# A change to a kernel

A Trainium2 kernel in Tile. Each change is traced through the code before it is run; then its result is given, and at the end why.

## The inputs

From the reference program:

~~~python
D_MODEL = 2048
BATCH = 1
SEQ = 256
DEPTH = 1
N_DIFF_HEADS = 8
DIFF_QK_DIM = 64
DIFF_V_DIM = 2 * DIFF_QK_DIM
N_DSA_HEADS = 8
DSA_HEAD_DIM = 128
N_IDX_HEADS = 16
IDX_DIM = 64
INDEX_TOPK = 256
D_FF = ((8 * D_MODEL // 3 + 255) // 256) * 256
ROPE_THETA = 500000.0
ROPE_FRACTION = 4
Q_BLOCK = 128
ADA_CHUNKS = 6
RMS_EPS = 1e-6
DIFF_Q = N_DIFF_HEADS * 2 * DIFF_QK_DIM
DIFF_K = N_DIFF_HEADS * 2 * DIFF_QK_DIM
DIFF_V = N_DIFF_HEADS * DIFF_V_DIM
DSA_Q = N_DSA_HEADS * DSA_HEAD_DIM
DSA_K = DSA_HEAD_DIM
DSA_V = DSA_HEAD_DIM
IDX_Q = N_IDX_HEADS * IDX_DIM
IDX_K = IDX_DIM
IDX_W = N_IDX_HEADS
PROJ_SIZES = (DIFF_Q, DIFF_K, DIFF_V, DSA_Q, DSA_K, DSA_V, IDX_Q, IDX_K, IDX_W)
PROJ_TOTAL = sum(PROJ_SIZES)
MIX_WIDTH = DIFF_V + N_DSA_HEADS * DSA_HEAD_DIM
N_HEADS = 16
QK_NOPE_DIM = 128
ROPE_DIM = 64
V_HEAD_DIM = 128
Q_LORA_RANK = 512
KV_LORA_RANK = 512
MLA_WIDTH = N_HEADS * V_HEAD_DIM
CONV_WIDTH = D_MODEL
CONV_K = 3
ROPE_THETA_2 = 10000.0
BLOCK_Q = 128
def setup_inputs(seed=0):
    out = dict(first_inputs(seed))
    for name, value in second_inputs(seed + 1).items():
        if name != "x":
            out[name + "_2"] = value
    return out
def setup_inputs(seed=0):
    import zlib
    import numpy as np
    out = dict(_drawn_inputs(seed))
    spreads = {}
    factors = {'lambda_q1': 8.0, 'q_a_norm_g_2': 8.0, 'kv_a_norm_g_2': 8.0, 'post_norm_g_2': 4.022}
    for name, (base, spread) in spreads.items():
        noise = np.random.default_rng([zlib.crc32(name.encode()), seed]).standard_normal(out[name].shape)
        drawn = base * np.exp(spread * noise) if base else spread * noise
        out[name] = __import__('jax').numpy.asarray(drawn.astype(out[name].dtype))
    for name, factor in factors.items():
        out[name] = (out[name] * factor).astype(out[name].dtype)
    return out
~~~

## The kernel

This version passes the check below. Parts that the changes do not touch are left out, as marked.

~~~python
import math
from collections import deque
from contextlib import ExitStack
import concourse.bass as bass
import concourse.tile as tile
from concourse import mybir
from concourse._compat import with_exitstack
F32 = mybir.dt.float32
R32 = mybir.dt.float32r
BF = mybir.dt.bfloat16
I32 = mybir.dt.int32
AF = mybir.ActivationFunctionType
OP = mybir.AluOpType
AX = mybir.AxisListType
P = 128
D = 2048
EPS = 1e-6
NEG = -1.0e30
TWO_PI = 2.0 * math.pi
MAGIC = 12582912.0
CW1 = 6.28125
CW2 = 0.0019350051879882812
CW3 = 3.0199159819e-07
PI_LO = 3.1415925
N_RAW = 4
N_SPLIT = 4
# ... lines 27 to 33 stand in the diff
class Handle:
    def __init__(self):
        self.done = False
@with_exitstack
def kernel_body(ctx: ExitStack, tc: tile.TileContext, a, freq, out):
    nc = tc.nc
    ctx.enter_context(nc.allow_low_precision("operands split exactly into two parts"))
    cst = ctx.enter_context(tc.tile_pool(name="cst", bufs=1))
    bigp = ctx.enter_context(tc.tile_pool(name="big", bufs=1))
    rawp = ctx.enter_context(tc.tile_pool(name="raw", bufs=N_RAW))
    whp = ctx.enter_context(tc.tile_pool(name="wh", bufs=N_SPLIT))
    wlp = ctx.enter_context(tc.tile_pool(name="wl", bufs=N_SPLIT))
    wk = ctx.enter_context(tc.tile_pool(name="wk", bufs=4))
# ... lines 47 to 51 left out
    V, A, G = nc.vector, nc.scalar, nc.gpsimd
# ... lines 53 to 66 left out
    slots = deque(range(14))
    slot_of = {}
    def big(name, shape=(P, 8, 256), dt=F32):
        i = slots.popleft()
        t = bigp.tile(list(shape), dt, name=name, tag=f"b{i}")
        slot_of[name] = i
        return t
    def free(*names):
        for n in names:
            slots.append(slot_of.pop(n))
    def wtile(shape=(P, 512), dt=F32, tag="w", bufs=4, name="w"):
        return wk.tile(list(shape), dt, name=name, tag=tag, bufs=bufs)
    def hold(name="hold"):
        return wtile(tag="hold", bufs=2, name=name)
# ... lines 81 to 92 left out
    def tp_bank():
        if state["ada_free"]:
            state["flip"] = (state["flip"] + 1) % 3
            if state["flip"] == 0:
                return psx.tile([P, 512], F32, name="tpb", tag="ada")
# ... lines 98 to 110 left out
    def spawn(gen, name=None):
        h = Handle()
        if name is not None:
            H[name] = h
        e = [gen, clock["t"], h]
        if step_gen(e):
            bg.append(e)
        return h
# ... lines 119 to 129 left out
    def require(names, where):
        t0 = clock["t"]
        while not all(x in H and H[x].done for x in names):
            assert bg, (names, where)
            tick(True)
        if clock["t"] > t0:
            LOG.append((round(clock["t"] - t0, 1), names, where))
    def flush():
        while bg:
            tick(True)
# ... lines 140 to 149 stand in the diff
            while k < len(self.kcs):
                item = {"kind": "w", "grp": self, "kcs": self.kcs[k:k + 4]}
                for j in range(k, min(k + 4, len(self.kcs)), 2):
# ... lines 153 to 165 stand in the diff
                u["last"] = i
                for t in ts:
                    last[t] = i
            return [{"kind": "mm", "unit": u, "ts": ts, "ends": [t for t in ts if last[t] == i],
                     "fin": u["last"] == i} for i, (u, ts) in enumerate(seq)]
    def run(steps):
        items, units, seen = [], [], set()
        for s in steps:
            if s["kind"] == "mm":
                u = s["unit"]
                if id(u) not in seen:
                    seen.add(id(u))
                    u["idx"] = len(units)
                    units.append(u)
                    if "pos" not in u["item"]:
                        u["item"]["pos"] = len(items)
                        u["item"]["left"] = 0
                        items.append(u["item"])
                    u["item"]["left"] += 1
            elif s["kind"] == "ada":
                s["item"]["pos"] = len(items)
                s["item"]["left"] = 1
                items.append(s["item"])
        pos = {"dma": 0, "split": 0}
        unit_done = [False] * len(units)
        first_open = 0
        def pump_dma():
            while pos["dma"] < len(items):
                i = pos["dma"]
                if i >= N_RAW and items[i - N_RAW]["left"]:
                    return
                it = items[i]
                it["tile"] = rawp.tile([P, 2048], F32, name="raw", tag="raw")
# ... lines 199 to 205 stand in the diff
                else:
                    it["load"](it["tile"])
                pos["dma"] += 1
        def pump_split(cur):
            while pos["split"] < len(units):
                i = pos["split"]
                if i > cur + LOOK or i - N_SPLIT >= first_open:
                    return
                u = units[i]
                if u["item"]["pos"] >= pos["dma"]:
                    return
                g = u["grp"]
                m = len(u["kcs"])
                src = u["item"]["view"][:, u["off"]:u["off"] + m, :]
                wh = whp.tile([P, 2, 512], R32, name="wh", tag="wh")
                wl = wlp.tile([P, 2, 512], R32, name="wl", tag="wl")
                u["wh"], u["wl"] = wh, wl
                A.activation(wh[:, :m, :g.n], src, AF.Copy)
                V.tensor_sub(wl[:, :m, :g.n], src, wh[:, :m, :g.n])
                u["item"]["left"] -= 1
# ... lines 226 to 232 stand in the diff
                continue
# ... lines 234 to 242 stand in the diff
            g = u["grp"]
            if g.need is not None:
                require([x for t in ts for x in g.need(u["kcs"], t)], g.name)
            while pos["split"] <= u["idx"]:
                n0 = pos["split"]
                pump_dma()
                pump_split(u["idx"])
                assert pos["split"] > n0, g.name
            for i, kc in enumerate(u["kcs"]):
                for t in ts:
                    if t not in g.ps:
                        g.ps[t] = mm_bank()
                    hi, lo = g.lhs(kc, t)
                    o = g.ps[t][:, :g.n]
                    fs, ls = kc == g.kcs[0], kc == g.kcs[-1]
                    mi = T.matmul(o, hi, u["wh"][:, i, :g.n], start=fs, stop=False)
                    if fs and t == 0:
                        MARK.append((g.name, mi.ins.name))
                    T.matmul(o, hi, u["wl"][:, i, :g.n], start=False, stop=False)
                    T.matmul(o, lo, u["wh"][:, i, :g.n], start=False, stop=ls)
                if i + 1 < len(u["kcs"]):
                    tick()
            if s["fin"]:
                unit_done[u["idx"]] = True
                while first_open < len(units) and unit_done[first_open]:
                    first_open += 1
            pump_split(u["idx"])
            for t in s["ends"]:
                spawn(g.post(t, g.ps[t][:, :g.n]), f"{g.name}.{t}")
            tick()
    def merge(xs, ys, frac=1.0):
        res, j = [], 0
        nx = max(1, int(frac * len([x for x in xs if x["kind"] == "mm"])))
        i = 0
        for x in xs:
            res.append(x)
            if x["kind"] == "mm":
                i += 1
                while j < len(ys) and (j + 1) * nx <= i * len(ys) + 0:
                    res.append(ys[j])
# ... lines 283 to 285 left out
    def call(fn):
        return {"kind": "call", "fn": fn}
# ... lines 288 to 295 left out
    v1 = wtile(tag="P", bufs=3, name="v1")
# ... lines 297 to 305 left out
    x_t = []
    for t in range(2):
        xt = big(f"x{t}", (P, D))
# ... lines 309 to 311 left out
        x_t.append(xt)
# ... lines 313 to 317 left out
    V.tensor_scalar(negi, ident, NEG, None, op0=OP.mult)
# ... lines 319 to 356 left out
    def tables():
        v2 = wtile(tag="P", bufs=3, name="v2")[:, :P]
# ... lines 359 to 367 left out
        V.tensor_scalar(gdiff, col2[:, 8:9], 0.8, None, op0=OP.mult)
        for i, nm in enumerate(("positions", "positions_2")):
            G.dma_start(pos[:, 2 * i:2 * i + 2], a[nm].rearrange("o (t p) -> p (o t)", p=P),
# ... lines 371 to 381 left out
        for t in range(2):
            V.tensor_scalar(ang_[:, t * NF:t * NF + 24], fr[:, 0:24], posf[:, t:t + 1], None, op0=OP.mult)
            V.tensor_scalar(ang_[:, t * NF + 24:(t + 1) * NF], fr[:, 24:NF], posf[:, 2 + t:3 + t], None,
                            op0=OP.mult)
        yield 4
        for nm, quarter in (("sin", 0.0), ("cos", 0.25)):
            V.tensor_scalar(kk, ang, 1.0 / TWO_PI, quarter, op0=OP.mult, op1=OP.add)
            V.tensor_scalar(kk, kk, MAGIC, None, op0=OP.add)
            V.tensor_scalar(kk, kk, MAGIC, None, op0=OP.subtract)
            V.scalar_tensor_tensor(red, kk, -CW1, ang, op0=OP.mult, op1=OP.add)
# ... lines 392 to 398 left out
        for rot, (o, h, f) in ROPE.items():
# ... lines 400 to 402 left out
            V.tensor_scalar(rsin[:, :, o:o + h], sv, -1.0, None, op0=OP.mult)
# ... lines 404 to 406 left out
        for i, nm in enumerate(("lambda_q1", "lambda_q2", "lambda_k1", "lambda_k2")):
            ap = a[nm]
# ... lines 409 to 416 left out
        V.tensor_scalar(nlam, nlam, 0.2, None, op0=OP.subtract)
    def rstd_of(ssq, n, width, name="rstd"):
        k = ssq.shape[1]
        v = small(k, name + "v")
        V.tensor_scalar(v, ssq, 1.0 / width, EPS, op0=OP.mult, op1=OP.add)
# ... lines 422 to 426 left out
        V.tensor_reduce(r, s4, axis=AX.X, op=OP.add)
# ... lines 428 to 440 left out
    def mk_pair(name):
        return ([big(f"{name}h0", dt=R32), big(f"{name}h1", dt=R32)],
                [big(f"{name}l0", dt=R32), big(f"{name}l1", dt=R32)])
    def free_pair(name):
        free(f"{name}h0", f"{name}h1", f"{name}l0", f"{name}l1")
    def put_quad(pair, q, t, src, scale=None):
# ... lines 447 to 450 left out
        if scale is None:
            A.activation(h, src, AF.Copy)
            V.tensor_sub(l, src, h)
        else:
            A.activation(h, src, AF.Copy, scale=scale)
            V.scalar_tensor_tensor(l, src, scale, h, op0=OP.mult, op1=OP.subtract)
    def ada_item(load, use, after=lambda: None):
        return {"kind": "ada", "item": {"kind": "ada", "load": load, "use": use}, "after": after}
# ... lines 459 to 461 left out
    hid = {}
# ... lines 463 to 466 left out
    def ada_chunk(ci):
        k0, nk = CH[ci]
        w = nk * P
        per = 1024 // w
        st = {}
        def mk(i):
            def load(tl):
                v = tl.rearrange("p (s c n) -> p s c n", s=2, n=w)
                for s in range(2):
                    nc.sync.dma_start(v[:, s], w_ada[i * per * P:(i + 1) * per * P,
                                                     s * D + k0 * P:s * D + k0 * P + w]
                                      .rearrange("(c p) n -> p c n", p=P))
            def use(tl):
                if i == 0:
                    st["ps"] = psx.tile([P, 512], F32, name="ada", tag="ada")
                v = tl.rearrange("p (s c n) -> p s c n", s=2, n=w)
                for c in range(per):
                    kc = i * per + c
                    for s in range(2):
                        r = 32 * (s + 2 * (c % 2))
                        T.matmul(st["ps"][r:r + 32, :w], crep[:, kc, :], v[:, s, c, :],
                                 start=kc < 2, stop=kc >= 14, tile_position=(0, r),
                                 skip_group_check=True)
            def after():
                if (i + 1) * per == 16:
                    spawn(ada_chunk_fin(ci, st["ps"]), f"h{ci}")
            return ada_item(load, use, after)
        return [mk(i) for i in range(16 // per)]
    def ada_chunk_fin(ci, ps):
        k0, nk = CH[ci]
        w = nk * P
        sb = wtile(name="adasb")
        A.activation(sb[:, :w], ps[:, :w], AF.Copy)
        yield 3.0
        pb = quad_transpose(sb[:, :w])
# ... lines 502 to 509 left out
        for kc in range(k0, k0 + nk, 2):
            tl, j = nT[kc // 8], kc % 8
            for d in range(2):
                V.tensor_scalar(tl[:, j + d, :], tl[:, j + d, :], Acol[:, kc + d:kc + d + 1],
                                tcol[:, kc + d:kc + d + 1], op0=OP.mult, op1=OP.add)
            h = hid["hi"][kc // 8][:, j:j + 2, :]
            A.activation(h, tl[:, j:j + 2, :], AF.Copy)
            V.tensor_sub(hid["lo"][kc // 8][:, j:j + 2, :], tl[:, j:j + 2, :], h)
            yield 0
        if ci == 4:
            free("nT0", "nT1")
    def ada_full(which, fin):
        st = {}
        def mk(kc):
            def load(tl):
                nc.sync.dma_start(tl, w_ada[kc * P:(kc + 1) * P, which * D:(which + 1) * D])
            def use(tl):
                if kc == 0:
                    st["ps"] = psx.tile([P, 512], F32, name="ada", tag="ada")
# ... lines 529 to 532 left out
            def after():
                if kc == 15:
                    spawn(fin(st["ps"]), f"ada{which}")
            return ada_item(load, use, after)
        return [mk(kc) for kc in range(16)]
    def col_fin(dst, boff, scale_g=None):
        def gen(ps):
            sb = wtile(name="adasb")
            A.activation(sb, ps, AF.Copy)
            yield 5.0
            pb = quad_transpose(sb)
            d = dst.rearrange("p (j b) -> p b j", b=4)
            V.tensor_copy(d, pb[:, :, 0:P:32])
            V.tensor_add(dst, dst, col1[:, boff:boff + 16])
            if scale_g is not None:
                V.scalar_tensor_tensor(dst, dst, 1.0, col1[:, scale_g:scale_g + 16], op0=OP.add,
                                       op1=OP.mult)
# ... lines 550 to 564 stand in the diff
            for j in range(4):
                pb = tp_bank()
                T.matmul(pb, ident[:, 32 * j:32 * j + 1].to_broadcast([P, P]), br, start=True, stop=True)
# ... lines 568 to 586 stand in the diff
            V.tensor_scalar(xs, xs, r, None, op0=OP.mult)
            pb = quad_transpose(xs)
            d = nT[q // 2][:, 4 * (q % 2):4 * (q % 2) + 4, t * P:(t + 1) * P]
            if q % 4 == 3:
# ... lines 591 to 597 stand in the diff
        for t in range(2):
            acc[nm, t] = big(f"acc{nm}{t}", (P, D))
    def acc_ap(c0, n, t):
        return acc["ABC"[c0 // D], t][:, c0 % D:c0 % D + n]
    w_in = a["w_in"][0]
    def post_acc(c0, n, first):
        def post(t, ps):
            d = acc_ap(c0, n, t)
            if first:
                A.activation(d, ps, AF.Copy)
            elif t == 0:
                V.tensor_add(d, ps, d)
            else:
                w = wtile(name="pa")
                A.activation(w[:, :n], ps, AF.Copy)
# ... lines 613 to 620 left out
    def chunk_of(kc):
        return [i for i, (k0, nk) in enumerate(CH) if k0 <= kc < k0 + nk][0]
    def win_groups(cols, kcs, first, tag):
        s = []
        for c0, n in cols:
            g = Grp(f"win{c0}_{tag}", w_in, c0, n, kcs, lhs1, post_acc(c0, n, first),
                    need=lambda ks, t: [f"h{chunk_of(k)}" for k in ks])
# ... lines 628 to 630 left out
    def idx_gen():
        iqT = big("iqT")
        misc = hid["misc"]
        for t in range(2):
            rope(acc["C", t][:, 256:1344].rearrange("p (n d) -> p n d", d=64)[:, :, 0:16], 16, t)
            V.tensor_scalar(iws[:, t, :], acc["C", t][:, 1344:1360], 1.0 / 32.0, None, op0=OP.mult)
# ... lines 637 to 642 left out
            A.activation(zk[0:64, 0, t * P:(t + 1) * P], pb[0:64, :P], AF.Copy)
            A.activation(zk[64:128, 1, t * P:(t + 1) * P], pb[64:128, :P], AF.Copy)
            yield 2.0
            for q in range(2):
                pb = quad_transpose(acc["C", t][:, 256 + 512 * q:768 + 512 * q])
                A.activation(iqT[:, 4 * q:4 * q + 4, t * P:(t + 1) * P], pb, AF.Copy)
                yield 2.0
        I = misc[:, 256:768].rearrange("p (t k) -> p t k", t=2)
        live = {}
# ... lines 652 to 661 left out
            r = wtile(tag="P", bufs=3, name="rel")
            A.activation(r[:, :2 * nk], live[it][:, :2 * nk], AF.Relu)
            live[it] = r
        def s2(it):
            t, p = it
            nk = P * (t + 1)
            r = live.pop(it)
            d = I[:, t, :nk]
            for j in range(2):
                w = iws[:, t, 2 * p + j:2 * p + j + 1]
                x = r[:, j * nk:(j + 1) * nk]
                if p == 0 and j == 0:
                    V.tensor_scalar(d, x, w, None, op0=OP.mult)
                else:
                    V.scalar_tensor_tensor(d, x, w, d, op0=OP.mult, op1=OP.add)
        yield from pipe([(t, p) for t in range(2) for p in range(8)], [s0, s1, s2], [0.0, 0.8, 1.6], 2.0)
        free("iqT")
        M = hid["M01"]
        for t in range(2):
            d = I[:, t, t * P:(t + 1) * P]
            V.scalar_tensor_tensor(d, caus, -3.0e38, d, op0=OP.mult, op1=OP.add)
# ... lines 683 to 693 left out
    def softmax_stage(b, nk, scale, name):
        b3 = b[:, :2 * nk].rearrange("p (j k) -> p j k", j=2)
        nm = small(2, "nm")
        V.tensor_reduce(nm, b3, axis=AX.X, op=OP.max, negate=True)
        V.tensor_scalar(nm, nm, scale, None, op0=OP.mult)
        pt = wtile(tag="P", bufs=3, name=name)
        p3 = pt[:, :2 * nk].rearrange("p (j k) -> p j k", j=2)
        sm = small(2, "sums")
        for j in range(2):
            A.activation(p3[:, j, :], b3[:, j, :], AF.Exp, bias=nm[:, j:j + 1], scale=scale,
                         accum_out=sm[:, j:j + 1])
        return p3, sm
    def dsa_prep():
        sqT = big("sqT")
        hid["sqT"] = sqT
        misc = hid["misc"]
        for t in range(2):
# ... lines 711 to 713 left out
            for q in range(2):
                pb = quad_transpose(acc["B", t][:, 1024 + 512 * q:1536 + 512 * q])
                A.activation(sqT[:, 4 * q:4 * q + 4, t * P:(t + 1) * P], pb, AF.Copy)
                yield 2.5
            pb = quad_transpose(acc["C", t][:, 0:P])
            A.activation(misc[:, t * P:(t + 1) * P], pb[:, 0, :], AF.Copy)
            yield 2.5
    def dsa_gen():
# ... lines 722 to 724 left out
        mh, ml = big("mh1", dt=R32), big("ml1", dt=R32)
        hid["mh1"], hid["ml1"] = mh, ml
        scale = P ** -0.5
        live = {}
# ... lines 729 to 742 left out
        def sC(it):
# ... lines 744 to 746 left out
            for j in range(2):
                V.tensor_scalar(p3[:, j, :], p3[:, j, :], r[:, j:j + 1], None, op0=OP.mult)
        def sD(it):
            t, p = it
            p3, _ = live.pop(it)
            pb = tp_bank()
            if p % 2 == 0:
                live["PT"] = [wtile(tag="PT", bufs=2, name="pt") for _ in range(t + 1)]
# ... lines 755 to 758 left out
            for kt in range(t + 1):
                A.activation(live["PT"][kt][:, (p % 2) * 256:(p % 2) * 256 + 256],
                             pb[:, 2 * kt * P:2 * (kt + 1) * P], AF.Copy)
        def sE(it):
# ... lines 763 to 771 left out
            A.activation(h, pb3, AF.Copy)
            V.tensor_sub(ml[:, 4 * q:4 * q + 4, t * P:(t + 1) * P], pb3, h)
        yield from pipe([(t, p) for t in range(2) for p in range(4)], [sA, sB, sC, sD, sE],
                        [0.0, 0.8, 3.4, 7.5, 10.6], 3.2)
        free("sqT", "misc", "accC0", "accC1")
    def diff_gen():
        while not done("dsa"):
            yield POLL
        kTz = [big("kTz0", (P, 4, 2, 256)), big("kTz1", (P, 4, 2, 256))]
        dqT = big("dqT")
# ... lines 782 to 788 left out
        for t in range(2):
            for q in range(2):
                pb = quad_transpose(acc["A", t][:, 1024 + 512 * q:1536 + 512 * q])
                A.activation(kTz[q][0:64, :, 0, t * P:(t + 1) * P], pb[0:64], AF.Copy)
# ... lines 793 to 795 left out
                A.activation(dqT[:, 4 * q:4 * q + 4, t * P:(t + 1) * P], pb, AF.Copy)
                yield 2.5
        free("accA0", "accA1")
# ... lines 799 to 802 left out
        mh, ml = big("mh0", dt=R32), big("ml0", dt=R32)
        hid["mh0"], hid["ml0"] = mh, ml
        scale = 64 ** -0.5
        live = {}
# ... lines 807 to 819 left out
        def sC(it):
# ... lines 821 to 824 left out
            V.tensor_scalar(p3[:, 0, :], p3[:, 0, :], r[:, 0:1], None, op0=OP.mult)
            V.scalar_tensor_tensor(p3[:, 0, :], p3[:, 1, :], r[:, 1:2], p3[:, 0, :], op0=OP.mult, op1=OP.add)
        def sD(it):
            t, h = it
            p3, _ = live.pop(it)
# ... lines 830 to 836 left out
            A.activation(pt[:, o:o + P * (t + 1)], pb[:, :P * (t + 1)], AF.Copy)
        def sE(it):
# ... lines 839 to 850 left out
            A.activation(o_sb, pb, AF.Copy)
            live["o"] = o_sb
        def sF(it):
# ... lines 854 to 858 left out
            A.activation(sq, o_sb, AF.Square)
# ... lines 860 to 862 left out
            for j in range(4):
                V.tensor_scalar(o_sb[:, j * P:(j + 1) * P], o_sb[:, j * P:(j + 1) * P], r[:, j:j + 1], None,
                                op0=OP.mult)
        def sG(it):
# ... lines 867 to 872 left out
            A.activation(hh, pb, AF.Copy, scale=gdiff)
            V.scalar_tensor_tensor(ml[:, 4 * q:4 * q + 4, t * P:(t + 1) * P], pb, gdiff, hh, op0=OP.mult,
                                   op1=OP.subtract)
        yield from pipe([(t, h) for t in range(2) for h in range(8)], [sA, sB, sC, sD, sE, sF, sG],
                        [0.0, 0.8, 3.4, 7.5, 10.6, 11.6, 16.0], 3.2)
        set_state("sc_free", True)
        free("kTz0", "kTz1", "dqT", "accB0", "accB1")
    def start_idx():
        require(["tables"], "idx")
        set_state("sc_free", False)
        hid["misc"] = big("misc", (P, D))
        hid["M01"] = wtile((P, 2, 256), BF, tag="hold", bufs=2, name="M01")
        spawn(idx_gen(), "idx")
    def start_dsa():
        spawn(dsa_prep(), "dsaprep")
        spawn(dsa_gen(), "dsa")
    def win_over():
        free_pair("h1")
# ... lines 891 to 897 stand in the diff
    steps += merge(win_groups(IDX_G + S_G, range(4, 8), False, "c2"), ada_chunk(3), 0.8)
    steps += merge(win_groups(IDX_G + S_G, range(8, 12), False, "c3"), ada_chunk(4), 0.8)
    steps += win_groups(IDX_G, range(12, 16), False, "c4") + [call(start_idx)]
    steps += win_groups(S_G, range(12, 16), False, "c4") + [call(start_dsa)]
    gate_a = ada_full(2, row_fin("Ga", 2, "g_attn_post"))
    shift_f = ada_full(3, col_fin(tfcol, 80))
    scale_f = ada_full(4, col_fin(Afcol, 96, 32))
    gate_f = ada_full(5, row_fin("Gf", 5, "g_ffn_post"))
    sd = win_groups(D_G, range(4, 16), False, "d")
    nd = [i for i, x in enumerate(sd) if x["unit"]["grp"].c0 == 2048][0]
    sd.insert(nd, call(start_diff))
# ... lines 909 to 916 left out
    def mo_alloc():
        win_over()
        hid["mo"] = True
        for t in range(2):
            mo[t] = big(f"mo{t}", (P, D))
    def x_reload():
        for t in range(2):
            xr[t] = big(f"xr{t}", (P, D))
            G.dma_start(xr[t], a["x"][0, t * P:(t + 1) * P, :])
    def post_o1(g):
        def post(t, ps):
            A.activation(mo[t][:, 512 * g:512 * (g + 1)], ps, AF.Copy)
            yield 0
        return post
    def post_norm_in(dst, ss, g, gain, fin):
        def post(t, ps):
            d = dst[t][:, 512 * g:512 * (g + 1)]
            V.tensor_add(d, ps, d)
            A.activation(wtile(name="junk"), d, AF.Square, accum_out=ss[:, t, g:g + 1])
# ... lines 936 to 940 left out
    def resid(t, q, r, src, x):
        xs = x[t][:, 512 * q:512 * (q + 1)]
        V.scalar_tensor_tensor(xs, src[t][:, 512 * q:512 * (q + 1)], r, xs, op0=OP.mult, op1=OP.add)
        return xs
    def put_split(pair, q, t, m3, eng):
        hi, lo = pair
        k = 4 * q
        h = hi[k // 8][:, k % 8:k % 8 + 4, t * P:(t + 1) * P]
        if eng is A:
            A.activation(h, m3, AF.Copy)
        else:
            V.tensor_copy(h, m3)
        V.tensor_sub(lo[k // 8][:, k % 8:k % 8 + 4, t * P:(t + 1) * P], m3, h)
    def fin_o(t):
        while not done("ada3", "ada4"):
            yield POLL
        if "h2" not in hid:
            hid["h2"] = mk_pair("h2")
        yield 0.5
        r = rstd_of(sum4(sso[:, t, :]), 1, D)
        s4 = small(4, "rn4")
        for q in range(4):
            xs = resid(t, q, r, mo, xr)
            A.activation(wtile(name="junk"), xs, AF.Square, accum_out=s4[:, q:q + 1])
        r2 = rstd_of(sum4(s4), 1, D)
        dg = wtile(name="dg")[:, :P]
        V.tensor_scalar(dg, ident, r2, None, op0=OP.mult)
        yield 4.5
        for q in range(4):
# ... lines 970 to 974 left out
            m3 = wtile(name="hm").rearrange("p (c q) -> p c q", q=P)
            for j in range(4):
                k = 4 * q + j
                A.activation(m3[:, j, :], pb[:, j * P:(j + 1) * P], AF.Identity, scale=Afcol[:, k:k + 1],
                             bias=tfcol[:, k:k + 1])
            put_split(hid["h2"], q, t, m3, V)
            mark(f"h2.{t}.{q}")
            yield 0.4
    so1, so2 = [], []
# ... lines 984 to 993 stand in the diff
        free("mh0", "ml0", "mh1", "ml1")
    DFF = 5632
    w_gate, w_up, w_down = a["w_gate"][0], a["w_up"][0], a["w_down"][0]
    lhs2 = lambda kc, t: hilo_lhs(*hid["h2"])(kc, t)
    sil = {}
    ffacc = [None, None]
    parts = [(0, 4), (4, 4), (8, 3)]
    def post_gate(g):
        def post(t, ps):
            sil[t] = hold("sil")
# ... lines 1004 to 1016 left out
    def ff_alloc():
        for t in range(2):
            ffacc[t] = big(f"ffacc{t}", (P, D))
    def post_down(g, p):
        def post(t, ps):
            d = ffacc[t][:, 512 * g:512 * (g + 1)]
            if p == 0:
                A.activation(d, ps, AF.Copy)
# ... lines 1025 to 1028 left out
    x2d = drp.tile([2 * P, D], F32, name="x2d")
# ... lines 1030 to 1032 left out
    def fin_f(t):
        if "h3" not in hid:
            free_pair("h2")
            hid["h3"] = mk_pair("h3")
        yield 0.5
        r = rstd_of(sum4(ssf[:, t, :]), 1, D)
        xs = [resid(t, q, r, ffacc, xr) for q in range(2)]
        yield 2.0
        for q in range(4):
            pb = quad_transpose(xs[q])
            m3 = wtile(name="hm").rearrange("p (c q) -> p c q", q=P)
# ... lines 1044 to 1054 stand in the diff
                         accum_out=s4[:, q:q + 1])
        G.tensor_copy(r3[:, t, 0:1], rstd_of(sum4(s4), 1, D))
# ... lines 1057 to 1062 stand in the diff
        if p == 0:
# ... lines 1064 to 1085 stand in the diff
    w_in2 = a["w_in_2"]
    lhs3 = lambda kc, t: hilo_lhs(*hid["h3"])(kc, t)
# ... lines 1088 to 1097 stand in the diff
        A.activation(wtile(name="junk"), x, AF.Square, accum_out=ss)
        r = rstd_of(ss, 1, 512)
        V.tensor_scalar(x, x, r, None, op0=OP.mult)
        yield
        pb = quad_transpose(x)
        m = wtile(name="lm")
        m3 = m.rearrange("p (c q) -> p c q", q=P)
        V.tensor_mul(m3, pb, col2[:, goff:goff + 4][:, :, None].to_broadcast([P, 4, P]))
        h = dst[:, 0:4, t * P:(t + 1) * P]
        A.activation(h, m3, AF.Copy)
# ... lines 1108 to 1113 stand in the diff
        yield from lora_norm(w, hid["qaT"], 0, t)
    def post_ck0(t, ps):
        cks[t] = hold("ck")
        A.activation(cks[t][:, 0:288], ps, AF.Copy, scale=r3[:, t, 0:1])
        yield 0
    def post_ck1(t, ps):
        A.activation(cks[t][:, 288:512], ps[:, 0:224], AF.Copy, scale=r3[:, t, 0:1])
        V.tensor_scalar(krope[:, t, :], ps[:, 224:288], r3[:, t, 0:1], None, op0=OP.mult)
        yield
        yield from lora_norm(cks[t], hid["ckT"], 4, t)
        yield
        rope(krope[:, t:t + 1, :], 64, t)
        kd = wtile(name="kd")
        V.tensor_copy(kd[:, :P].rearrange("p (r d) -> p r d", r=2),
                      krope[:, t:t + 1, :].to_broadcast([P, 2, 64]))
        yield
# ... lines 1130 to 1138 stand in the diff
    G_MLA, G_CONV, Z_MLA = 11328, 13376, 1088
    uT = {}
    mtok = {}
    def conv_alloc():
        hid["y"] = mk_pair("y")
    def post_cin(t, ps):
        sil[t] = hold("ci")
        A.activation(sil[t], ps, AF.Copy, scale=r3[:, t, 0:1])
        yield 0
    def post_cgate(g):
        def post(t, ps):
            w = wtile(name="u")
            V.scalar_tensor_tensor(w, ps, r3[:, t, 0:1], sil[t], op0=OP.mult, op1=OP.mult)
            yield
            if g not in uT:
                uT[g] = big(f"uT{g}", (P, 2, 4, 256))
            u = uT[g]
            A.activation(u[:, 0, :, t * P:(t + 1) * P], quad_transpose(w), AF.Copy)
            yield
            if t == 1:
                for j in range(4):
                    k = 4 * g + j
                    V.tensor_scalar(u[:, 1, j, :], u[:, 0, j, :], col2[:, 48 + k:49 + k], None, op0=OP.mult)
                    V.scalar_tensor_tensor(u[:, 1, j, 1:256], u[:, 0, j, 0:255], col2[:, 32 + k:33 + k],
                                           u[:, 1, j, 1:256], op0=OP.mult, op1=OP.add)
                    V.scalar_tensor_tensor(u[:, 1, j, 2:256], u[:, 0, j, 0:254], col2[:, 16 + k:17 + k],
                                           u[:, 1, j, 2:256], op0=OP.mult, op1=OP.add)
                    yield
        return post
    def post_zconv(t, ps):
        sil[t] = hold("zc")
        A.activation(sil[t], ps, AF.Silu, scale=r3[:, t, 0:1])
        yield 0
    def post_bgate(g):
        def post(t, ps):
            w = wtile(name="m")
            V.scalar_tensor_tensor(w, ps, r3[:, t, 0:1], sil[t], op0=OP.mult, op1=OP.mult)
# ... lines 1176 to 1184 left out
            if t == 1:
                free(f"uT{g}")
        return post
    csteps = [call(conv_alloc)]
    for g in range(4):
        for nm, c0, post in (("cin", C_IN, post_cin), ("cgate", C_GATE, post_cgate(g)),
                             ("zconv", Z_CONV, post_zconv), ("bgate", B_GATE, post_bgate(g))):
            csteps += Grp(f"{nm}{g}", w_in2, c0 + 512 * g, 512, range(16), lhs3, post).steps()
    steps += csteps
    yc = [None, None]
    def yc_alloc():
        for t in range(2):
            yc[t] = big(f"yc{t}", (P, D))
    def post_oconv(g):
        def post(t, ps):
            A.activation(yc[t][:, 512 * g:512 * (g + 1)], ps, AF.Copy)
# ... lines 1201 to 1203 left out
    steps.append(call(yc_alloc))
    for g in range(4):
        steps += Grp(f"oconv{g}", a["w_o_conv_2"], 512 * g, 512, range(16), lhs_y, post_oconv(g),
                     need=lambda ks, t: [f"bgate{k // 4}.{t}" for k in ks]).steps()
    knT, vt, qnT = [None, None], [None, None], [None, None]
    def kv_alloc():
        free_pair("y")
        for i in range(2):
            knT[i] = big(f"knT{i}")
            vt[i] = big(f"vt{i}", (P, D))
    def q_alloc():
        free("ckT")
        for i in range(2):
            qnT[i] = big(f"qnT{i}", (P, 16, P))
        hid["qrT"] = big("qrT")
    def lat_lhs(nm):
        return lambda kc, t: (hid[nm][:, kc, t * P:(t + 1) * P], hid[nm][:, 4 + kc, t * P:(t + 1) * P])
    def post_kv(g):
        def post(t, ps):
# ... lines 1223 to 1226 left out
            A.activation(vt[t][:, 256 * g:256 * (g + 1)].rearrange("p (h d) -> p h d", h=2),
                         p3[:, :, P:2 * P], AF.Copy)
# ... lines 1229 to 1231 left out
            A.activation(knT[h // 8][:, h % 8:h % 8 + 2, t * P:(t + 1) * P], pb, AF.Copy)
        return post
    def post_q(g):
        def post(t, ps):
# ... lines 1236 to 1238 left out
            A.activation(qw[:, :256].rearrange("p (h d) -> p h d", h=2), p3[:, :, 0:P], AF.Copy)
# ... lines 1240 to 1243 left out
            A.activation(qnT[t][:, 2 * g:2 * g + 2, :], pb[:, 0:2, :], AF.Copy)
        return post
    steps.append(call(kv_alloc))
    for g in range(8):
        steps += Grp(f"kvb{g}", a["w_kv_b_2"], 512 * g, 512, range(4), lat_lhs("ckT"), post_kv(g),
                     need=lambda ks, t: ["ck1.0", "ck1.1"]).steps()
    steps.append(call(q_alloc))
    for g in range(8):
        steps += Grp(f"qb{g}", a["w_q_b_2"], 384 * g, 384, range(4), lat_lhs("qaT"), post_q(g),
                     need=lambda ks, t: ["qa.0", "qa.1"]).steps()
    at = [None, None]
    def mla_gen():
        while not done(*[f"{n}{g}.{t}" for n in ("kvb", "qb") for g in range(8) for t in range(2)]):
            yield POLL
        free("qaT")
        scale = 1.0 / math.sqrt(192.0)
        live = {}
        qrT = hid["qrT"]
        def sA(it):
            t, p = it
            if p == 0:
                at[t] = big(f"at{t}", (P, D))
# ... lines 1266 to 1277 left out
        def sB(it):
# ... lines 1279 to 1284 left out
            if t == 0 and p == 7:
                free("qnT0")
        def sC(it):
            t, p = it
            p3 = live.pop(it)
# ... lines 1290 to 1296 left out
            A.activation(pt[:, :2 * (t + 1) * P], pb[:, :2 * (t + 1) * P], AF.Copy)
        def sD(it):
# ... lines 1299 to 1302 left out
            for pp in (p - 1, p):
                pt = live.pop(("PT", t, pp))
# ... lines 1305 to 1311 left out
            r = live.pop(("r", t, p // 2))
# ... lines 1313 to 1315 left out
        yield from pipe([(t, p) for t in range(2) for p in range(8)], [sA, sB, sC, sD],
                        [0.0, 0.8, 5.0, 8.0], 5.0)
        set_state("sc_free", True)
        free("qnT1", "qrT", "knT0", "knT1", "vt0", "vt1")
    def start_mla():
        set_state("sc_free", False)
        spawn(mla_gen(), "mla")
    def post_gconv(g):
        def post(t, ps):
# ... lines 1325 to 1327 left out
            V.scalar_tensor_tensor(y, th, 1.0, y, op0=OP.add, op1=OP.mult)
            yield 0
        return post
    def post_z(g):
        def post(t, ps):
            th = wtile(name="thz")
            A.activation(th, ps, AF.Tanh, scale=r3[:, t, 1:2])
            V.scalar_tensor_tensor(th, th, 1.0, ps, op0=OP.add, op1=OP.mult)
# ... lines 1336 to 1342 left out
            V.scalar_tensor_tensor(d, d, r3[:, t, 1:2], th, op0=OP.mult, op1=OP.mult)
# ... lines 1344 to 1346 left out
    steps.append(call(start_mla))
    for g in range(4):
        steps += Grp(f"gconv{g}", w_in2, G_CONV + 512 * g, 512, range(16), lhs3, post_gconv(g)).steps()
    for g in range(4):
        steps += Grp(f"zmla{g}", w_in2, Z_MLA + 512 * g, 512, range(16), lhs3, post_z(g),
                     need=(lambda ks, t: ["mla"]) if g else None).steps()
    thm = [None, None]
    def thm_alloc():
        for t in range(2):
            thm[t] = big(f"thm{t}", (P, D))
# ... lines 1357 to 1361 left out
    steps.append(call(thm_alloc))
    for g in range(4):
        steps += Grp(f"gmla{g}", w_in2, G_MLA + 512 * g, 512, range(16), lhs3, post_gmla(g)).steps()
    def mer_alloc():
        free_pair("h3")
        free("at0", "at1")
        hid["mer"] = mk_pair("mer")
    def post_omla(g):
        def post(t, ps):
            d = thm[t][:, 512 * g:512 * (g + 1)]
            V.scalar_tensor_tensor(d, d, 1.0, ps, op0=OP.add, op1=OP.mult)
# ... lines 1373 to 1377 left out
    steps.append(call(lambda: require([f"zmla{g}.{t}" for g in range(4) for t in range(2)], "mer")))
    steps.append(call(mer_alloc))
    for g in range(4):
        steps += Grp(f"omla{g}", a["w_o_mla_2"], 512 * g, 512, range(16), lhs_att, post_omla(g)).steps()
# ... lines 1382 to 1384 left out
    def out_alloc():
        free_pair("att")
        ap = a["post_norm_g_2"]
        hid["gp"] = big("gp", (P, D))
        G.dma_start(hid["gp"], bass.AP(tensor=ap.tensor, offset=ap.offset, ap=[[0, P], [1, D]]))
        for t in range(2):
            x2[t] = big(f"x2{t}", (P, D))
            G.dma_start(x2[t], x2d[t * P:(t + 1) * P, :])
    def ot_alloc():
        for t in range(2):
            ot[t] = big(f"ot{t}", (P, D))
    def post_out(g):
        def post(t, ps):
            s = slice(512 * g, 512 * (g + 1))
            A.activation(wtile(name="junk"), ps, AF.Square, accum_out=ssz[:, t, g:g + 1])
            V.tensor_mul(ot[t][:, s], ps, hid["gp"][:, s])
            yield 0
            if g == 3:
                r = rstd_of(sum4(ssz[:, t, :]), 1, D)
                for q in range(4):
                    s = slice(512 * q, 512 * (q + 1))
                    V.scalar_tensor_tensor(ot[t][:, s], ot[t][:, s], r, x2[t][:, s], op0=OP.mult, op1=OP.add)
                    nc.sync.dma_start(out[0, t * P:(t + 1) * P, s], ot[t][:, s])
        return post
    lhs_mer = lambda kc, t: hilo_lhs(*hid["mer"])(kc, t)
# ... lines 1410 to 1416 stand in the diff
        "w_in", "lambda_q1", "lambda_k1", "lambda_q2", "lambda_k2", "g_diff_sub", "w_o", "w_gate", "w_up",
        "w_down", "positions_2", "pre_norm_g_2", "w_in_2", "q_a_norm_g_2", "w_q_b_2", "kv_a_norm_g_2",
        "w_kv_b_2", "conv_w_2", "w_o_mla_2", "w_o_conv_2", "w_out_2", "post_norm_g_2"]
def kernel(**inputs):
    import numpy as _np
    import concourse.bacc as _bacc
    import concourse.tile as _tile
# ... lines 1424 to 1444 left out
~~~

## The check

Each version is built for the chip and then run in the instruction-level simulator with its race detector on. The run must end, and the outputs must be finite and agree with the reference within bounds. A version can fail by a data race, a semaphore race, a deadlock, NaN or inf, wrong values, a read of memory that it has not written, or a refusal by the build. The simulator fills memory that was never written with NaN and refuses most reads of bytes that still belong to an earlier tile. Tile gives a tile its slot at its first write; tiles of one tag take their slots in the order in which the code first writes them, while other ready work may be reordered; a deadlock over slots is found when the kernel is built. The race detector takes semaphore waits and drains, with what follows from them, as order. Queue order serves between TensorE's matmuls and transposes, except in the row-tile case below; on another engine it does not order a compute instruction's write after an earlier compute instruction's read, whatever the distance. It also counts as data races, when nothing orders them, two engines on one PSUM bank and 32-partition quadrant, reads included; two matmuls from different row tiles of one tiling mode into one bank and quadrant; and two Pool instructions in which different Q7 cores both read or both write the same 16 partitions, the cores being counted from each operand's start partition. A wait on an engine's compute instruction covers its earlier compute instructions. Most reads of SBUF or PSUM bytes last written under another tensor's name are refused, padding included.

## Change 1, to the kernel above

~~~diff
--- before.py
+++ after.py
@@ -27,7 +27,6 @@
 LOOK = 3
 WAIT = 3.2
 POLL = 1.0
-SPL = 2
 ACC_COLS = 5456
 LOG = []
 MARK = []
@@ -140,10 +139,10 @@
     def done(*names):
         return all(x in H and H[x].done for x in names)
     class Grp:
-        def __init__(self, name, w, c0, n, kcs, lhs, post, need=None, wk0=0, begin=0, end=0):
+        def __init__(self, name, w, c0, n, kcs, lhs, post, need=None, ts=(0, 1), end=1):
             self.name, self.w, self.c0, self.n, self.kcs = name, w, c0, n, list(kcs)
             self.lhs, self.post, self.need = lhs, post, need
-            self.wk0, self.begin, self.end = wk0, begin, end
+            self.ts, self.end = ts, end
             self.ps = {}
         def steps(self):
             units, k = [], 0
@@ -153,13 +152,11 @@
                     units.append({"grp": self, "item": item, "off": j - k, "kcs": self.kcs[j:j + 2]})
                 k += 4
             nu = len(units)
-            b = max(self.begin, 1)
-            e = max(b, nu - max(self.end, 1))
-            seq = []
-            if b:
-                seq += [(u, (0,)) for u in units[:b]] + [(u, (1,)) for u in units[:b]]
-            seq += [(u, (0, 1)) for u in units[b:e]]
-            if e < nu:
+            if len(self.ts) == 1:
+                seq = [(u, self.ts) for u in units]
+            else:
+                e = max(1, nu - self.end)
+                seq = [(units[0], (0,)), (units[0], (1,))] + [(u, (0, 1)) for u in units[1:e]]
                 seq += [(u, (0,)) for u in units[e:]] + [(u, (1,)) for u in units[e:]]
             last = {}
             for i, (u, ts) in enumerate(seq):
@@ -199,7 +196,7 @@
                 if it["kind"] == "w":
                     g = it["grp"]
                     kcs = it["kcs"]
-                    r0 = (kcs[0] - g.wk0) * P
+                    r0 = kcs[0] * P
                     src = g.w[r0:r0 + len(kcs) * P, g.c0:g.c0 + g.n].rearrange("(c p) n -> p c n", p=P)
                     it["view"] = it["tile"][:, :len(kcs) * g.n].rearrange("p (c n) -> p c n", n=g.n)
                     nc.sync.dma_start(it["view"], src)
@@ -226,7 +223,6 @@
                 pos["split"] += 1
                 pump_dma()
         pump_dma()
-        pump_split(0)
         for s in steps:
             if s["kind"] == "call":
                 s["fn"]()
@@ -234,9 +230,9 @@
             if s["kind"] == "ada":
                 s["item"]["use"](s["item"]["tile"])
                 s["item"]["left"] = 0
+                s["after"]()
                 pump_dma()
                 pump_split(max(0, first_open))
-                s["after"]()
                 tick()
                 continue
             u, ts = s["unit"], s["ts"]
@@ -550,15 +546,21 @@
         return gen
     def row_fin(name, which, gname):
         def gen(ps):
-            br, gr = hold("br"), wtile(name="gr")
+            if which == 5:
+                bt = big("brt", (P, D))
+                br, gr, sb = bt[:, 0:512], bt[:, 512:1024], bt[:, 1024:1536]
+            else:
+                br, gr, sb = hold("br"), wtile(name="gr"), wtile(name="adasb")
             for j in range(4):
                 for dst, ap, o in ((br, a["b_ada"], which * D), (gr, a[gname], 0)):
                     G.dma_start(dst[32 * j:32 * j + 32, :],
                                 bass.AP(tensor=ap.tensor, offset=ap.offset + o + 512 * j,
                                         ap=[[0, 32], [1, 512]]))
-            V.tensor_add(br, ps, br)
+            A.activation(sb, ps, AF.Copy)
+            yield
+            V.tensor_add(br, sb, br)
             V.tensor_mul(br, br, gr)
-            yield
+            yield 5.0
             while "mo" not in hid:
                 yield POLL
             hid[name] = big(name, (P, D))
@@ -568,19 +570,25 @@
                 A.activation(hid[name][:, 512 * j:512 * (j + 1)], pb, AF.Copy)
                 yield
             if which == 5:
+                free("brt")
                 set_state("ada_free", True)
         return gen
     ssx = cst.tile([P, 2, 4], F32, name="ssx")
+    first = ada_chunk(0)
+    firsts = []
+    for i, it in enumerate(first):
+        firsts.append(big(f"ada{i}", (P, D)))
+        it["item"]["load"](firsts[i])
     for q in range(4):
-        for t in range(2):
-            xs = x_t[t][:, 512 * q:512 * (q + 1)]
-            if t == 0:
-                A.activation(wtile(name="junk"), xs, AF.Square, accum_out=ssx[:, t, q:q + 1])
-            else:
-                V.scalar_tensor_tensor(wtile(name="junk"), xs, 1.0, xs, op0=OP.mult, op1=OP.mult,
-                                       accum_out=ssx[:, t, q:q + 1])
+        xs = x_t[0][:, 512 * q:512 * (q + 1)]
+        A.activation(wtile(name="junk"), xs, AF.Square, accum_out=ssx[:, 0, q:q + 1])
     nT.extend([big("nT0"), big("nT1")])
     for t in range(2):
+        if t == 1:
+            for q in range(4):
+                xs = x_t[1][:, 512 * q:512 * (q + 1)]
+                V.scalar_tensor_tensor(wtile(name="junk"), xs, 1.0, xs, op0=OP.mult, op1=OP.mult,
+                                       accum_out=ssx[:, 1, q:q + 1])
         r = rstd_of(sum4(ssx[:, t, :]), 1, D)
         for q in range(4):
             xs = x_t[t][:, 512 * q:512 * (q + 1)]
@@ -591,7 +599,9 @@
                 V.tensor_copy(d, pb)
             else:
                 A.activation(d, pb, AF.Copy)
-    free("x0", "x1")
+        for i in (2 * t, 2 * t + 1):
+            first[i]["item"]["use"](firsts[i])
+    free("x0", "x1", "ada0", "ada1", "ada2", "ada3")
     hid["hi"], hid["lo"] = mk_pair("h1")
     acc = {}
     for nm in ("A", "B", "C"):
@@ -891,7 +901,8 @@
     def start_diff():
         spawn(diff_gen(), "diff")
     steps = []
-    steps += ada_chunk(0) + [call(lambda: spawn(tables(), "tables"))]
+    first[3]["after"]()
+    steps += [call(lambda: spawn(tables(), "tables"))]
     allc = IDX_G + S_G + D_G
     steps += merge(win_groups(allc, range(0, 2), True, "c0"), ada_chunk(1), 0.8)
     steps += merge(win_groups(allc, range(2, 4), False, "c1"), ada_chunk(2), 0.8)
@@ -984,10 +995,10 @@
     for g in range(4):
         so1 += Grp(f"wo1_{g}", w_o, 512 * g, 512, range(8, 16), mix_hi, post_o1(g),
                    need=lambda ks, t: ["dsa"]).steps()
-    for g in range(4):
+    for g, ts in ((0, (0, 1)), (1, (0, 1)), (2, (0, 1)), (3, (0,)), (3, (1,))):
         so2 += Grp(f"wo2_{g}", w_o, 512 * g, 512, range(0, 8), mix_hi,
                    post_norm_in(mo, sso, g, "Ga", fin_o),
-                   need=lambda ks, t: ["diff", "ada2"], end=SPL if g == 3 else 0).steps()
+                   need=lambda ks, t: ["diff", "ada2"], ts=ts).steps()
     steps += [call(mo_alloc)] + merge(so1, scale_f)
     steps += [call(x_reload)] + so2
     def after_o():
@@ -1044,11 +1055,12 @@
             for j in range(4):
                 k = 4 * q + j
                 A.activation(m3[:, j, :], pb[:, j, :], AF.Copy, scale=col1[:, 112 + k:113 + k])
-            put_split(hid["h3"], q, t, m3, V)
+            put_split(hid["h3"], q, t, m3, A)
             if q < 2:
                 xs.append(resid(t, q + 2, r, ffacc, xr))
             mark(f"h3.{t}.{q}")
-            yield 0.4
+            yield 0.8
+        yield 2.0
         s4 = small(4, "rn4")
         for q in range(4):
             A.activation(wtile(name="junk"), xr[t][:, 512 * q:512 * (q + 1)], AF.Square,
@@ -1057,6 +1069,9 @@
         V.tensor_scalar(r3[:, t, 1:2], r3[:, t, 0:1], 0.5, None, op0=OP.mult)
         park(t)
         mark(f"r3.{t}")
+    def rel_mo():
+        free("mo0", "mo1", "Ga")
+        ff_alloc()
     lhs_act = lambda p: (lambda kc, t: hilo_lhs(*hid["act"])(kc - 4 * parts[p][0], t))
     fsteps = []
     for p, (g0, ng) in enumerate(parts):
@@ -1064,22 +1079,20 @@
             fsteps.append(call(after_o))
         fsteps.append(call(act_alloc))
         for g in range(g0, g0 + ng):
+            if g == 1:
+                fsteps.append(call(rel_mo))
             for nm, w, post in (("gate", w_gate, post_gate(g)), ("up", w_up, post_up(g, g - g0))):
-                fsteps += Grp(f"{nm}{g}", w, 512 * g, 512, range(16), lhs2, post,
-                              need=lambda ks, t: [f"h2.{t}.{k // 4}" for k in ks],
-                              begin=SPL if nm + str(g) == "gate0" else 0).steps()
-        if p == 0:
-            def rel_mo():
-                free("mo0", "mo1", "Ga")
-                ff_alloc()
-            fsteps.append(call(rel_mo))
+                for ts in ((0,), (1,)) if nm + str(g) == "gate0" else ((0, 1),):
+                    fsteps += Grp(f"{nm}{g}", w, 512 * g, 512, range(16), lhs2, post,
+                                  need=lambda ks, t: [f"h2.{t}.{k // 4}" for k in ks], ts=ts).steps()
         for g in range(4):
             post = post_down(g, p) if p < 2 else post_norm_in(ffacc, ssf, g, "Gf", fin_f)
             def need(ks, t, p=p, g0=g0):
                 r = [f"up{k // 4}.{t}" for k in ks]
                 return r + (["ada5"] if p == 2 else [])
-            fsteps += Grp(f"down{p}_{g}", w_down, 512 * g, 512, range(4 * g0, 4 * (g0 + ng)), lhs_act(p),
-                          post, need=need, end=SPL if (p, g) == (2, 3) else 0).steps()
+            for ts in ((0,), (1,)) if (p, g) == (2, 3) else ((0, 1),):
+                fsteps += Grp(f"down{p}_{g}", w_down, 512 * g, 512, range(4 * g0, 4 * (g0 + ng)), lhs_act(p),
+                              post, need=need, ts=ts).steps()
     nf = len(fsteps) // 4
     steps += gate_f[:5] + merge(fsteps[:nf], gate_f[5:])
     steps += fsteps[nf:]
@@ -1088,10 +1101,11 @@
     need3 = lambda ks, t: [f"h3.{t}.{k // 4}" for k in ks]
     krope = cst.tile([P, 2, 64], F32, name="krope")
     cks = {}
+    def start2a():
+        free_pair("act")
+        hid["qaT"] = big("qaT", dt=R32)
     def start2():
         free("ffacc0", "ffacc1", "xr0", "xr1", "Gf")
-        free_pair("act")
-        hid["qaT"] = big("qaT", dt=R32)
         hid["ckT"] = big("ckT", dt=R32)
     def lora_norm(x, dst, goff, t):
         ss = small(1, "lss")
@@ -1108,6 +1122,8 @@
         V.tensor_sub(dst[:, 4:8, t * P:(t + 1) * P], m3, h)
     def post_qa(t, ps):
         require([f"r3.{t}"], "qa")
+        if "qaT" not in hid:
+            start2a()
         w = wtile(name="qa")
         A.activation(w, ps, AF.Copy, scale=r3[:, t, 0:1])
         yield
@@ -1130,9 +1146,9 @@
         pb = quad_transpose(kd[:, :P])
         A.activation(zk[0:64, 0, t * P:(t + 1) * P], pb[0:64, 0, :], AF.Copy)
         A.activation(zk[64:128, 1, t * P:(t + 1) * P], pb[64:128, 0, :], AF.Copy)
-    steps += Grp("qa", w_in2, 0, 512, range(16), lhs3, post_qa, need=need3, begin=SPL).steps()
+    for ts in ((0,), (1,)):
+        steps += Grp("qa", w_in2, 0, 512, range(16), lhs3, post_qa, need=need3, ts=ts).steps()
     steps.append(call(start2))
-    steps.insert(len(steps) - 1 - 8, steps.pop())
     steps += Grp("ck0", w_in2, 512, 288, range(16), lhs3, post_ck0).steps()
     steps += Grp("ck1", w_in2, 800, 288, range(16), lhs3, post_ck1).steps()
     C_IN, B_GATE, C_GATE, Z_CONV = 3136, 5184, 7232, 9280
@@ -1410,7 +1426,7 @@
     steps += [call(out_alloc), call(ot_alloc)]
     for g in range(4):
         steps += Grp(f"wout{g}", a["w_out_2"], 512 * g, 512, range(16), lhs_mer, post_out(g),
-                     need=lambda ks, t: [f"omla{k // 4}.{t}" for k in ks], end=SPL if g == 3 else 0).steps()
+                     need=lambda ks, t: [f"omla{k // 4}.{t}" for k in ks], end=2).steps()
     run(steps)
     flush()
 _INS = ["x", "c", "positions", "w_ada", "b_ada", "g_attn_pre", "g_attn_post", "g_ffn_pre", "g_ffn_post",
~~~

### Trace

1. Hunks in order.
 - `SPL` goes; `Grp` loses `wk0`, `begin` and gains `ts`, `end=1`; `steps()` builds another `seq`.
 - `run`: `r0 = kcs[0] * P`; `pump_split(0)` goes; `after()` of an ada step moves before the pumps.
 - `row_fin`: copies PSUM `ps` to `sb`; for `which == 5` takes big tile `brt` for `br, gr, sb`, otherwise tags "hold" and "w"; yields move.
 - Prologue: four big tiles `ada0..ada3` hold the chunk 0 weights, whose matmuls go between the x transposes; squares of `x1` move; `first[3]["after"]()` is called while steps are built.
 - `wo2_3`, `gate0`, `down2_3`, `qa` become two groups, one per t; `wout` gets `end=2`.
 - `fin_f`: `put_split` on ScalarE, longer yields. `rel_mo` moves to before g = 1. `start2` is split into `start2a` (act, qaT) and `start2`.

2. `seq` by hand. With 8 units and end=1: e = 7, giving u0 (0,), u0 (1,), u1..u6 (0,1), u7 (0,), u7 (1,), 10 steps. With 1 unit (win c0): e = max(1,0) = 1, giving u0 (0,), u0 (1,), and both tails are empty. With 2 units (kvb): e = 1, giving u0 twice, u1 twice. Every (unit, t) occurs once, kc ascending per t, so `start` at `kcs[0]` and `stop` at `kcs[-1]` hold. With `ts=(1,)`: eight steps, `last` holds only t=1, `ends` = [1] at step 7. Each of the two groups has its own `g.ps` and units, and reloads its weights.

3. Can the split window stall under the new shapes? Unit i is split only if `i - N_SPLIT < first_open`. With `end=2`, u6 (0), u7 (0), u6 (1), u7 (1): during these first_open is at least 6 of the group, and u7 - 4 = 3 < 6. Single-t units finish at their only step. The assertion `pos["split"] > n0` holds as long as the item is loaded; item i loads when item i-4 has `left` 0, and four items back is fully split by then. Without `pump_split(0)`, the loop `while pos["split"] <= u["idx"]` performs the first split itself.

4. Ada steps in a row, `gate_f[:5]`: each sets `left = 0` before `pump_dma()`, so the raw tile of the next is loaded. `after()` before the pumps only changes emission order; the raw tile's last read is in `use`, already emitted.

5. Prologue. `win_groups` c0 covers kc 0..1 and needs only chunk 0, and c1 covers 2..3, so CH[0] has nk = 2: w = 256, per = 4, four items. `for i in (2 * t, 2 * t + 1)` gives 0,1 then 2,3, matching the four `firsts`. Each `load` fills s=2, c=4, n=256 = 2048 columns, both halves, so every column `use` reads is written under that name. `crep` is written in lines left out; nothing printed shows it coming after this place, and `tables()`, which follows, shows no write of it.
 PSUM flags: kc 0 starts at r = 0, 32; kc 1 at 64, 96; kc 14, 15 stop. The four outputs are different column tiles of one row tile (`tile_position=(0, r)`) in different quadrants of the bank; the Trainium skill's PSUM page makes the zero region bank × written quadrants, so no start clears another's bits. The transposes between go to other tiles, and two live tiles never share a bank.

6. Does the square of `x1` see unscaled data? In the new loop `ssx[:, 1, q]` is computed at the head of t == 1, before `V.tensor_scalar(xs, xs, r...)` for that t; t = 0 scales only `x_t[0]`. Yes. `sum4(ssx[:, 0, :])` has all four columns written.

7. Slots in the prologue: x 2 + ada 4 + nT 2 = 8 of 14. After `free("x0", "x1", "ada0", ...)`, all of whose reads are emitted, h1 takes 4 and acc 6: 2 + 4 + 6 = 12. Fits as before.

8. `first[3]["after"]()`: (3+1)*4 == 16, so `ada_chunk_fin(0, st["ps"])` is spawned as `h0` and its first step copies `ps` into `sb`. Its later steps need `hid["hi"]`, which is set by `mk_pair("h1")` before. The first win group requires `h0`, so ticks run it. Closed.

9. `row_fin`, which == 2: `gr` and `sb` now live across a yield in tag "w", bufs 4. Question: can a fifth "w" tile block their release? Their last readers `V.tensor_add(br, sb, br)` and `V.tensor_mul(br, br, gr)` write no new tile and, by data, depend only on `sb`, `br`, `gr`, all first written earlier in code. A first write that stands after these readers in the code and waits does not hold them back. No cycle appears. `br` keeps its "hold" slot as it did.

10. `row_fin`, which == 5: `brt` columns 0:512, 512:1024, 1024:1536. The DMAs cover partitions 32j..32j+31 for j = 0..3, all 128; `sb` is written by the ACT copy of the whole `ps`. The unused columns 1536:2048 are not read. `V.tensor_add` has two SBUF inputs starting at partition 0. The matmul's rhs `br` is a [128, 512] F32 slice, read before `free("brt")`.

11. Does `brt` find a slot? After `rel_mo`: xr 2, h2 4, act 4, ffacc 2 = 12; `brt` makes 13, `Gf` 14 of 14, then `brt` goes. This needs `rel_mo` before the last gate item. fsteps: 21·10 + 16 gate/up steps, 40 + 40 + 36 down steps, 5 calls = 347; nf = 86. `rel_mo` comes after 2 + 16 + 10 = 28 steps; the eleven items of `gate_f[5:]` are spread over the 86, the last at the end. So 14 suffice, and step 86 is still inside p = 0. With p = 2 `ada5` is required before down, so `brt` is gone before h3.

12. Is `rel_mo` too early? `mo` is last read in `fin_o` by `resid`, before any `h2.{t}.{q}` mark. gate0 (1,) and up0 require `h2.1.0..3`, so these reads are emitted. `Ga` is read in wo2's posts, which precede `fin_o`. Closed by the `need` on `h2.{t}.{k // 4}`.

13. The split wo2_3: after the (0,) group `fin_o(0)` may start while group (1,) runs. It reads `mo[0]`, `sso[:, 0, :]`, `xr[0]`, none of which t = 1 writes. h2 then brings mh/ml 4 + mo 2 + Ga 1 + xr 2 + 4 = 13.

14. The split down2_3: `fin_f(0)` calls `free_pair("h2")`; the last reader of h2 is up10, emitted before down2. Live: act 4, ffacc 2, xr 2, Gf 1, h3 4 = 13. `put_split(..., A)` reaches the branch `A.activation(h, m3, AF.Copy)`, whose R32 output form also stands in `put_quad`; m3 is not used past the yield.

15. `start2a`: runs in `post_qa(0)` after `require(["r3.0"])`. Freeing act then: every down matmul is emitted earlier, down2_3 (1,) included. Slots: 13 - 4 + qaT = 10. `start2` comes after both qa groups; `post_qa(1)` has required `r3.1`, and `park(t)` stands before `mark(f"r3.{t}")`, with the squares of xr before it. So ffacc, xr, Gf have no later reader. `ckT` is allocated before ck1's post uses it. `post_qa(1)` finds "qaT" in `hid`.

16. Nested waiting: `post_qa` calls `require` in the first step of `spawn`, before `bg.append(e)`, so the generator cannot re-enter itself, and `fin_f` advances by its own yields. Its evacuation of the qa bank waits only on emission of `r3`, not on a later bank.

17. Weighing. No step leaves a fault. The riskiest new accesses are `brt`, which fills the fourteenth slot together with `Gf`, and the early `rel_mo`; the order 28 < 86 and the `h2` needs close both. Residual risk lies in lines left out (`act_alloc`, bank pools, where `crep` is written). The forecast is that the version passes.

Verdict before the run: it passes the check (chance of passing: 85 in 100).

### Result

The version passed the check.

## Why change 1 passed

A near version deadlocked:

~~~text
DeadlockException: Deadlock detected!
Tile br_5950 (needed by I-5952, InstDMACopy from kernel.py::552) is waiting for a slot of tag 'hold' of pool 'wk' (bufs=2); all of that tag's slots are held by sil_5810, sil_5818.
Tile raw_6001 (needed by I-6002, InstDMACopy from kernel.py::202) is waiting for a slot of tag 'raw' (without tag= or offset=, a tile's tag is its name) of pool 'raw' (bufs=4); all of that tag's slots are held by raw_5878, raw_5912, raw_5962, raw_5964.
If the tiles on a line above must be live at the same time, raise bufs= for their tag or give some of them another tag.
  line 1453, in kernel: with _tile.TileContext(nc) as tc:
~~~

From that version to this one:

~~~diff
--- before.py
+++ after.py
@@ -547,5 +547,9 @@
     def row_fin(name, which, gname):
         def gen(ps):
-            br, gr = hold("br"), wtile(name="gr")
+            if which == 5:
+                bt = big("brt", (P, D))
+                br, gr, sb = bt[:, 0:512], bt[:, 512:1024], bt[:, 1024:1536]
+            else:
+                br, gr, sb = hold("br"), wtile(name="gr"), wtile(name="adasb")
             for j in range(4):
                 for dst, ap, o in ((br, a["b_ada"], which * D), (gr, a[gname], 0)):
@@ -553,5 +557,4 @@
                                 bass.AP(tensor=ap.tensor, offset=ap.offset + o + 512 * j,
                                         ap=[[0, 32], [1, 512]]))
-            sb = wtile(name="adasb")
             A.activation(sb, ps, AF.Copy)
             yield
@@ -568,4 +571,5 @@
                 yield
             if which == 5:
+                free("brt")
                 set_state("ada_free", True)
         return gen
@@ -1066,4 +1070,7 @@
         park(t)
         mark(f"r3.{t}")
+    def rel_mo():
+        free("mo0", "mo1", "Ga")
+        ff_alloc()
     lhs_act = lambda p: (lambda kc, t: hilo_lhs(*hid["act"])(kc - 4 * parts[p][0], t))
     fsteps = []
@@ -1073,13 +1080,10 @@
         fsteps.append(call(act_alloc))
         for g in range(g0, g0 + ng):
+            if g == 1:
+                fsteps.append(call(rel_mo))
             for nm, w, post in (("gate", w_gate, post_gate(g)), ("up", w_up, post_up(g, g - g0))):
                 for ts in ((0,), (1,)) if nm + str(g) == "gate0" else ((0, 1),):
                     fsteps += Grp(f"{nm}{g}", w, 512 * g, 512, range(16), lhs2, post,
                                   need=lambda ks, t: [f"h2.{t}.{k // 4}" for k in ks], ts=ts).steps()
-        if p == 0:
-            def rel_mo():
-                free("mo0", "mo1", "Ga")
-                ff_alloc()
-            fsteps.append(call(rel_mo))
         for g in range(4):
             post = post_down(g, p) if p < 2 else post_norm_in(ffacc, ssf, g, "Gf", fin_f)
~~~

The weak place is the gate row's workspace, taken while the feed-forward is still running. `merge(fsteps[:nf], gate_f[5:])` with nf = 86 puts the last ada item after the 83rd matmul step, the seventh of `up3`'s ten. By then gate3's posts have written both `sil` tiles through `hold("sil")`. `up3`'s own posts, not yet emitted, presumably release them in left-out lines.

The near version made `br` a third "hold" tile there, after `up3`'s eighth step of ten. The message shows `br_5950` waiting while `sil_5810` and `sil_5818` hold both slots, and `raw_6001` waiting behind four held raw tiles. The link from `br` to raw is not named.

`bt = big("brt", (P, D))` takes `br` out of that tag. The earlier `rel_mo` makes room: xr 2, h2 4, act 4, ffacc 2 is 12; `brt` and `Gf` make 14. With `mo0`, `mo1`, `Ga` still held it would be 15.

The older passing kernel also used `hold("br")`. There nf = 84 covered `up3` whole, so the last ada item followed its last step. The deciding rule, first writes of one tag in code order over two slots, comes from the check and the message; it decides here because `tc.manual_schedule()`, in a left-out line, makes each engine issue its instructions in the order written.

On a chip. No chip run of this version is shown, and a pass in the simulator leaves that open.

The trace in hindsight. The forecast was right. Steps 11 and 12 decided it: the fourteen-slot sum, 347 steps, nf = 86 and `rel_mo` after 28 all recount correctly. The reason is incomplete: step 10 checks only that `brt` is written where it is read, its start partitions and its free, and no step says that gate3's `sil` tiles fill "hold" when the last ada item is emitted, which is why `brt` exists. Step 9 asks about "w" and closes `br` with "as it did". Step 5 rested on a left-out line for `crep`; step 12's reads of `Ga` are left out too. The run settles both, as well as the doubts about `act_alloc` and the bank pools.

To carry over. When a change alters step counts that feed `merge`, recompute where the merged tail lands, and check that a tile first written there does not need a slot of a tag whose holders are released only by later-emitted steps.
